# A change to a kernel

A Trainium2 kernel in Tile. Each change is traced through the code before it is run; then its result is given, and at the end why.

## The inputs

From the reference program:

~~~python
D_MODEL = 1024
BATCH = 1
SEQ = 512
DEPTH = 2
GRID_W = 64
CTX_LEN = 256
HEAD_DIM = 64
ROPE_THETA = 10000.0
Q_BLOCK = 128
RMS_EPS = 1e-6
H_A = 8
NOPE_A = 64
ROPE_A = 32
V_A = 64
Q_LORA = 384
KV_LORA = 256
H_B = 8
KV_B = 2
G_B = H_B // KV_B
AB_IN = Q_LORA + KV_LORA + ROPE_A + H_B * HEAD_DIM + 2 * KV_B * HEAD_DIM
AB_OUT = H_A * V_A + H_B * HEAD_DIM
H_C = 16
WIN_R = 8
WIN_C = 16
C_WIDTH = H_C * HEAD_DIM
N_GROUPS = 4
EXPERTS_PER_GROUP = 8
N_EXPERTS = N_GROUPS * EXPERTS_PER_GROUP
TOP_K = 2
D_EXPERT = 512
MOE_BLOCK = 128
N_EVEN = (DEPTH + 1) // 2
N_ODD = DEPTH // 2
RET_HEADS = 4
RET_HEAD_DIM = 128
RET_CHUNK = 128
DSA_HEADS = 8
DSA_HEAD_DIM = 64
DSA_PATTERNS = ((128, 1), (512, 4), (2048, 16))
DSA_BLOCK = 128
T5_BUCKETS = 32
T5_MAX_DIST = 2048
MLSTM_HEADS = 4
MLSTM_HEAD_DIM = 256
MLSTM_CHUNK = 128
MLSTM_CONV = 4
D_FF = 2816
FFN_CONV = 3
LN_EPS = 1e-5
DEEPNORM_ALPHA = (2.0 * DEPTH) ** 0.25
DEEPNORM_BETA = (8.0 * DEPTH) ** -0.25
N_ODD_2 = DEPTH // 2
def setup_inputs(seed=0):
    out = dict(first_inputs(seed))
    for name, value in second_inputs(seed + 1).items():
        if name != "x":
            out[name + "_2"] = value
    return out
def setup_inputs(seed=0):
    import zlib
    import numpy as np
    out = dict(_drawn_inputs(seed))
    spreads = {}
    factors = {'norm_mix': 2.919,
     'mla_q_norm': 5.634,
     'mla_kv_norm': 3.095,
     'gqa_q_norm': 6.619,
     'gqa_k_norm': 6.248,
     'na_rpb': 8.0,
     'moe_b_rg': 8.0,
     'moe_b_re': 4.073,
     'rel_bias_2': 6.45,
     'odd_conv_w_2': 5.348,
     'ffn_conv_b_2': 8.0}
    for name, (base, spread) in spreads.items():
        noise = np.random.default_rng([zlib.crc32(name.encode()), seed]).standard_normal(out[name].shape)
        drawn = base * np.exp(spread * noise) if base else spread * noise
        out[name] = __import__('jax').numpy.asarray(drawn.astype(out[name].dtype))
    for name, factor in factors.items():
        out[name] = (out[name] * factor).astype(out[name].dtype)
    return out
~~~

## The kernel

This version passes the check below. Parts that the changes do not touch are left out, as marked.

~~~python
import math
from contextlib import ExitStack, contextmanager
import numpy as np
import concourse.bass as bass
from concourse import mybir
F32 = mybir.dt.float32
F32R = mybir.dt.float32r
BF = mybir.dt.bfloat16
I32 = mybir.dt.int32
U32 = mybir.dt.uint32
AF = mybir.ActivationFunctionType
ALU = mybir.AluOpType
AX = mybir.AxisListType
PSUM = bass.MemoryType.PSUM
DRAM = bass.MemoryType.DRAM
P = 128
D = 1024
S = 512
CTX = 256
GW = 64
GR = 8
NE = 32
DE = 512
DFF = 2816
EPS = 1e-6
LNE = 1e-5
ALPHA = (2.0 * 2) ** 0.25
# ... lines 28 to 33 stand in the diff
    return ap.bitcast(F32)
class Pinned:
    def __init__(self, tc, eng):
        self.tc, self.eng = tc, eng
    def __getattr__(self, name):
        fn = getattr(self.eng, name)
        def call(*a, **k):
            return self.tc.keep_in_program_order(fn(*a, **k))
        return call
class InOrder:
    def __init__(self, tc, nc):
        self.nc = nc
# ... lines 46 to 49 left out
class Ker:
    def __init__(self, tc, I, C, out, es):
        self.tc, self.nc, self.I, self.C, self.out = tc, tc.nc, I, C, out
# ... lines 53 to 57 left out
        self.dr = es.enter_context(self.pool(name="dr", bufs=1, space=DRAM))
        self.xp = es.enter_context(self.pool(name="xp", bufs=1))
        self.ident = self.const("ident", [P, P])
# ... lines 61 to 74 left out
    def banks(self):
        if not self.p8:
            self.p8 = self.es.enter_context(self.pool(name="p8", bufs=8, space=PSUM))
        return self.p8
    def pool(self, **k):
        if k.get("space") is not DRAM:
            k["reuse_waits"] = "tile"
        return self.tc.tile_pool(**k)
    def pad(self, es, n, side=None):
        self.npad = getattr(self, "npad", 0) + 1
        es.enter_context(self.pool(name=f"pad{self.npad}", bufs=1, side=side)).tile([P, n // 4], F32, name="pad")
    def const(self, name, shape, pool=None, dt=F32, tag=None):
        t = (pool or self.cp).tile(shape, dt, name=f"c_{name}", tag=tag or f"c_{name}", bufs=1)
        self.nc.scalar.dma_start(t, self.C[name])
        return t
    def rows(self, pool, ap, n, tag, bufs=None, eng=None):
# ... lines 91 to 111 left out
    def wchunk(self, src, pool=None, new=False, raw=None):
        if self.pre and not new:
            return self.pre.pop(0)
        if raw is None:
            raw = self.wraw(src)
        w = (pool or self.hlp).tile([P, 2] + list(src.shape[1:]), F32R, name="wh", tag="wh")
        hi, lo = w[:, 0], w[:, 1]
        keep = self.tc.keep_in_program_order if new else (lambda i: i)
        keep(self.nc.scalar.copy(hi, raw))
        keep((self.lo_eng or self.nc.vector).tensor_sub(lo, raw, f(hi)))
        return hi, lo
# ... lines 123 to 137 left out
    def dense_t(self, feat, tiles, w, evac, ps, pool, loads=None):
        ws = {}
        pre, n = self.hlp, self.nh + len(self.pre)
        with ExitStack() as es:
# ... lines 142 to 147 left out
            late = len(self.pre) == 4
            chunks(0)
            if not late:
                chunks(4)
            self.tiles_t(feat, tiles, ws, evac, ps, pool, loads, late and (lambda: chunks(4)))
    def tiles_t(self, feat, tiles, ws, evac, ps, pool, loads, more):
# ... lines 154 to 156 left out
        def half(t, c0):
            a = ps.tile([P, 512], F32, name="acc", tag="b")
            for k in range(8):
                hi, lo = ws[c0, k // 2 * 2]
                self.mm3(a, h[t][0][:, k, :], h[t][1][:, k, :], hi[:, k % 2, :], lo[:, k % 2, :], k == 0, k == 7)
            evac(t, c0, 512, a)
        tiles = list(tiles)
# ... lines 164 to 166 left out
        for grp in [tiles[:2]] + [[t] for t in tiles[2:]]:
# ... lines 168 to 171 left out
            if more:
                more()
                more = None
# ... lines 175 to 177 left out
    def warm(self, ps, src, n):
        a = ps.tile([P, 512], F32, name="warm", tag="b")
        for _ in range(n):
            self.tc.keep_in_program_order(self.nc.tensor.matmul(a, self.ident, src, start=True, stop=True))
    def split(self, hi, lo, src):
        self.nc.scalar.copy(hi, src)
        self.nc.vector.tensor_sub(lo, src, f(hi))
    def mm3(self, ps, ah, al, bh, bl, first, last):
        mm = self.nc.tensor.matmul
        mm(ps, ah, bh, start=first, stop=False)
        mm(ps, ah, bl, start=False, stop=False)
        mm(ps, al, bh, start=False, stop=last)
    def dense_s(self, hh, hl, tiles, w, K, groups, evac, ps, ck=2, lead=None, fill=()):
        KT = K // P
        fill = iter(fill)
        late = []
        def done(*a):
            late.append(evac(*a))
            while len(late) > 1:
                r = late.pop(0)
                if r:
                    r()
        for gi, grp in enumerate(groups):
            if not (lead and gi == 0):
                acc = {(c0, t): ps.tile([P, 512], F32, name="acc", tag="b") for (c0, n) in grp for t in tiles}
            def part(c0, n, t, k0, hi, lo):
                for k in range(hi.shape[1]):
                    kk = k0 + k
                    self.mm3(acc[c0, t][:, :n], hh[:, kk, t * P:(t + 1) * P], hl[:, kk, t * P:(t + 1) * P],
                             hi[:, k, :], lo[:, k, :], kk == 0, kk == KT - 1)
            def load(c0, n, k0, kn):
                return self.wchunk(w[k0 * P:(k0 + kn) * P, c0:c0 + n].rearrange("(k p) f -> p k f", p=P))
            if lead and gi == 0:
                ws = [(c0, n, k0, *load(c0, n, k0, min(ck, KT - k0))) for (c0, n) in grp for k0 in range(0, KT, ck)]
                acc = {}
                for t in tiles:
                    lead(t)
                    for (c0, n) in grp:
                        acc[c0, t] = ps.tile([P, 512], F32, name="acc", tag="b")
                        for (c1, n, k0, hi, lo) in ws:
                            if c1 == c0:
                                part(c0, n, t, k0, hi, lo)
                        done(t, c0, n, acc[c0, t][:, :n])
                continue
            for k0 in range(0, KT, ck):
                kn = min(ck, KT - k0)
                ws = []
                for (c0, n) in grp:
                    hi, lo = load(c0, n, k0, kn)
                    ws.append((c0, n, hi, lo))
                    if k0 + kn < KT:
                        for t in tiles:
                            part(c0, n, t, k0, hi, lo)
                        next(fill, lambda: None)()
                if k0 + kn == KT:
                    for t in tiles:
                        for (c0, n, hi, lo) in ws:
                            part(c0, n, t, k0, hi, lo)
                            done(t, c0, n, acc[c0, t][:, :n])
        if late[0]:
            late[0]()
    def dense_w(self, hh, hl, segs, w, K, cols, evac, ps, lead=0, part=None, step=None):
        KT = K // P
# ... lines 241 to 243 left out
        def prod(a, ws, at):
            for k in range(KT):
                self.mm3(a, ws[0][:, k, :], ws[1][:, k, :], at(hh[:, k]), at(hl[:, k]), k == 0, k == KT - 1)
# ... lines 247 to 260 left out
    def rstd(self, dst, src, inv_n, eps):
        nc = self.nc
        nc.scalar.activation(dst, src, AF.Sqrt, bias=self.eps[eps], scale=inv_n)
        nc.vector.reciprocal(dst, dst)
    def to_feat(self, src, hh, hl, t, ps, nk=8, k0=0, perm=None):
# ... lines 266 to 277 left out
        nc.scalar.activation(h if junk is None else junk, x, AF.Square, accum_out=ss)
# ... lines 279 to 293 left out
    def ada(self):
        nc = self.nc
        I = self.I
# ... lines 297 to 303 left out
    def ada_block(self, l, b, ap, ps, tag="b"):
        for p in self.ada_pieces(l, b, ap, ps, tag):
            p()
    def ada_pieces(self, l, b, ap, ps, tag, keep=None):
# ... lines 308 to 310 left out
        def tile(k):
            if k == 0:
                g["a"] = ps.tile([P, 512], F32, name="ad", tag=tag, bufs=3 if tag == "pt" else None)
                g["b"] = ap.tile([P, 512], F32, name="adab", tag="adab", bufs=1)
                nc.gpsimd.memset(g["b"], 0.0)
                for who in range(2):
                    nc.gpsimd.dma_start(self.quarters(g["b"], who), self.I["b_ada"][l, c0:c0 + 2048].rearrange("(j n) -> j n", j=4))
            for half in range(2):
                raw = self.wraw(self.I["w_ada"][l, k * P:(k + 1) * P, c0 + half * 1024:c0 + half * 1024 + 1024])
                for q in range(2):
                    j = half * 2 + q
                    nc.tensor.matmul(g["a"][j * 32:j * 32 + 32, :], self.ada_c[:, k, :], raw[:, q * 512:q * 512 + 512],
                                     start=k == 0, stop=k == 7)
            if k == 7:
                nc.vector.tensor_add(g["b"], g["b"], g["a"])
                if keep is not None:
                    keep.append(g["b"])
                    return
                for who in range(2):
                    nc.gpsimd.dma_start(self.mod[l, who, c0:c0 + 2048].rearrange("(j n) -> j n", j=4), self.quarters(g["b"], who))
# ... lines 331 to 333 left out
    def mod_rows(self, pool, l, who, i, tag, bufs=None, eng=None):
# ... lines 335 to 353 left out
    def spread2(self, pool, src, ps, tag, r0=0):
# ... lines 355 to 392 left out
    def attend(self, pool, pss, ps, groups, width, qw, fill=(), perm=None, pbufs=8, obufs=1, tbufs=3, ahead=1, sw=1024, sign=1.0):
        nc = self.nc
        fill = iter(fill)
# ... lines 396 to 435 left out
        for gi in range(len(groups) + ahead):
# ... lines 437 to 442 left out
            na, nb, i, j = len(a), len(b), 0, 0
# ... lines 444 to 467 left out
        self.nc.vector.tensor_reduce(nm, s, AX.X, ALU.max, negate=True)
    def mixer_ab(self, xO, begin=None):
        nc, tc, I = self.nc, self.tc, self.I
        NT = 6
        R = range(NT)
# ... lines 473 to 475 left out
        with ExitStack() as eo:
# ... lines 477 to 480 left out
            ea, ec = ExitStack(), ExitStack()
# ... lines 482 to 485 left out
            with ExitStack() as e3:
# ... lines 487 to 536 left out
                def evac(t, c0, n, acc):
                    dst = pA[:, t, c0:c0 + n] if c0 < 672 else pB[:, t, c0 - 672:c0 - 672 + n]
# ... lines 539 to 556 left out
                def latent(t):
                    for g0, gn in ((0, 3), (3, 2)):
# ... lines 559 to 561 left out
                        tmp = pc.tile([P, 3, P], F32, name="tmp", tag="tmp", bufs=2)
# ... lines 563 to 565 left out
                self.dense_s(hh, hl, R, I["ab_w_in"][0], D, [[(672, 384)], [(1056, 384)]], evac, ps,
                             fill=[lambda t=t: latent(t) for t in R])
# ... lines 568 to 602 left out
            with ExitStack() as e3:
# ... lines 604 to 687 left out
                early, late, ada = [], [], []
                tables = [self.rpb_tables(pp), self.dil_bias(pp, lambda: ps.tile([P, 512], F32, name="pt", tag="pt", bufs=3))]
                for t in R:
                    early += prep(t)
                    late += heads(t)
# ... lines 693 to 699 left out
                for i, p in enumerate(late):
                    steps[36 + i * 12 // len(late)].append(p)
# ... lines 702 to 707 left out
            sc = begin() if begin else None
            with ExitStack() as e1:
                pp = e1.enter_context(self.pool(name="abp", bufs=1))
                ps = e1.enter_context(self.pool(name="abps6", bufs=3, space=PSUM))
                self.pad(e1, 192, "right")
                self.weights(e1, 8, 0, "right")
                G = []
                def loads():
# ... lines 716 to 721 left out
                    if sc:
                        sc["loads"]()
                self.dense_t(lambda t, hh, hl: self.split(hh, hl, OT[:, :, t * P:(t + 1) * P]), R, I["ab_w_out"][0],
                             self.resid(pp, xO, lambda t: G[t >= 2], sc), ps, pp, loads)
        return sc
    def resid(self, pool, xO, G, sc=None):
        nc = self.nc
        def evac(t, c0, n, acc):
            tmp = pool.tile([P, 512], F32, name="rtmp", tag="rtmp", bufs=2)
            nc.vector.tensor_mul(tmp[:, :n], acc, G(t)[:, c0:c0 + n])
            nc.vector.tensor_add(xO[:, t, c0:c0 + n], xO[:, t, c0:c0 + n], tmp[:, :n])
            if sc and c0 + n == D:
                sc["tile"](t)
        return evac
    def scores(self, es, l, xO, t0, nt, who_of):
        nc, tc, I = self.nc, self.tc, self.I
        v = nc.vector
        T = nt * P
# ... lines 740 to 743 left out
        ps = es.enter_context(self.pool(name=f"mps{l}", bufs=3, space=PSUM))
        pl = es.enter_context(self.pool(name=f"mpl{l}", bufs=1, space=PSUM))
        hD = self.dr.tile([T, D], F32, name=f"hD{l}")
# ... lines 747 to 753 left out
        E = pk.tile([P, 2, nt, NE], BF, name="E")
        cb = pk.tile([P, nt, NE], BF, name="cb")
        r = pk.tile([P, 2, nt], F32, name="r")
        tri, one = (ph.tile([P, P], BF, name=n) for n in ("tri", "one"))
        gt = ph.tile([P, 4, nt], F32, name="gt")
        gx = ph.tile([P, nt, 4], F32, name="gx")
        Rm = ph.tile([P, 2, nt, P], BF, name="Rm")
        wp = pk.tile([P, 2, nt, 3], BF, name="wp")
        K = dict(E=E, cb=cb, r=r, wp=wp)
        C = {}
        def loads():
# ... lines 765 to 769 left out
            for w in who[::-1]:
                for i, x in enumerate(AB[w]):
                    nc.sync.dma_start(x, self.mod[l, w, (4 - i) * D:(5 - i) * D].partition_broadcast(P))
                v.scalar_tensor_tensor(AB[w][0], AB[w][0], 1.0, gn, ALU.add, ALU.mult)
            K["aid"] = self.const(f"aid{nt}", [P, 2, nt, 2], pk)
            C["desc"] = self.const("desc32", [P, NE], ph)
            C["iota"] = self.const("iota128", [P, P], ph)
            trf = self.const("tri", [P, P], ph)
            v.tensor_copy(tri, trf)
            nc.gpsimd.memset(one, 1.0)
        def tile(t):
            w = who_of(t)
            h = ph.tile([P, D], F32, name="mh", tag="mh", bufs=2)
            self.rms_mod_by(xO[:, t0 + t, :], AB[w][0], AB[w][1], h, hTs[t % 2].rearrange("p k t -> p (k t)"), 8)
            nc.scalar.dma_start(hD[t * P:(t + 1) * P, :], h)
            if t == nt - 1:
                self.warm(ps, xO[:, t0, 0:512], 5)
            hT = hTs[t % 2]
            for g in range(2):
                pt = ps.tile([P, 512], F32, name="pt", tag="b")
                for k in range(4):
                    nc.tensor.transpose(pt[:, k * P:(k + 1) * P], h[:, (g * 4 + k) * P:(g * 4 + k + 1) * P], self.ident)
                (nc.vector.tensor_copy if g else nc.scalar.copy)(
                    hT[:, g * 4:g * 4 + 4, :], pt.rearrange("p (k t) -> p k t", t=P))
            for k in range(8):
                nc.tensor.matmul(lgp[:, t, :], hT[:, k, :], wr[:, k, :], start=k == 0, stop=k == 7)
            if t == nt - 1:
                self.warm(ps, xO[:, t0, 0:512], 2)
            if t in ends:
                pick(ends[t], t + 1)
        ends = {nt - 3: 0, nt - 1: nt - 2}
        def pick(a, b):
# ... lines 802 to 804 left out
            def b3(ap, m):
                return ap.unsqueeze(2).broadcast_to([P, n, m])
            def row(ap, m):
                return ap.unsqueeze(1).broadcast_to([P, n, m])
# ... lines 809 to 812 left out
            v.reduce_max(gm, gl, axis=AX.X)
            def first_max(e, vals, mx, m):
# ... lines 815 to 817 left out
                v.reduce_max(x, e, axis=AX.X)
# ... lines 819 to 822 left out
            v.tensor_scalar(pen, og, -1.0, -NEG, ALU.add, ALU.mult)
            em = T3("em", NE)
            v.tensor_add(em.rearrange("p t (g e) -> p t g e", e=8), el.rearrange("p t (g e) -> p t g e", e=8),
                         pen.unsqueeze(3).broadcast_to([P, n, 4, 8]))
            v.reduce_max(m1, em, axis=AX.X)
            E0, E1 = E[:, 0, a:b], E[:, 1, a:b]
            first_max(E0, em, m1, NE)
            W = [self.marks(ph, E0, K["aid"][:, 0, a:b])]
            v.scalar_tensor_tensor(em, E0, 2 * NEG, em, ALU.mult, ALU.add)
            v.reduce_max(m2, em, axis=AX.X)
            first_max(E1, em, m2, NE)
            W.append(self.marks(ph, E1, K["aid"][:, 1, a:b]))
# ... lines 835 to 837 left out
            for t in range(a, b):
                for u in range(t):
                    nc.tensor.matmul(rv[:, t - a, :], one, cb[:, u, :], start=u == 0, stop=False)
                nc.tensor.matmul(rv[:, t - a, :], tri, cb[:, t, :], start=t == 0, stop=True)
            for k, e in enumerate((E0, E1)):
                tmp = T3("rtm", NE)
                v.tensor_mul(tmp, e, rv)
                v.reduce_sum(r[:, k, a:b], tmp, axis=AX.X)
                self.ranked(Rm[:, k, a:b], r[:, k, a:b], C["iota"])
                self.lists(sl, Rm[:, k, a:b], W[k], a == 0 and k == 0, b == nt and k == 1)
            v.tensor_sub(gx[:, a:b], gl, b3(gm, 4))
        def weights(wl):
# ... lines 850 to 853 left out
            keep(v.reduce_sum(gs, gx, axis=AX.X))
            keep(v.tensor_sub(m2, m2, m1))
            nc.scalar.activation(m2, m2, AF.Exp)
            v.scalar_tensor_tensor(gs, m2, 1.0, gs, ALU.add, ALU.mult)
# ... lines 858 to 860 left out
            for i in range(3):
                v.tensor_copy(wp[:, :, :, i], w)
                if i < 2:
                    v.tensor_sub(w, w, wp[:, :, :, i])
            sw = ps.tile([P, 512], F32, name="swp", tag="b")[:, :NE]
            for k in range(2):
                self.lists(sw, Rm[:, k], self.marks(ph, E[:, k], wp[:, k]), k == 0, k == 1)
                if k == 0:
                    self.warm(ps, xO[:, t0, 0:512], 1)
            v.tensor_copy(wl, sw)
        return dict(K=K, hD=hD, es=es, keep=keep, loads=loads, tile=tile, weights=weights, sl=sl)
    def marks(self, pool, sel, val):
        n, m, c = sel.shape[1], sel.shape[2], val.shape[2]
        W = pool.tile([P, n, c, m], BF, name="Wm", tag=f"Wm{n}{c}{m}", bufs=2 if n * c < 12 or m < NE else 1)
        (self.nc.vector if c > 2 else self.nc.gpsimd).tensor_tensor(W, sel.unsqueeze(2).broadcast_to([P, n, c, m]),
                                     val.unsqueeze(3).broadcast_to([P, n, c, m]), ALU.mult)
        return W
    def ranked(self, R, r, iota):
        n = r.shape[1]
        self.nc.vector.tensor_tensor(R, iota.unsqueeze(1).broadcast_to([P, n, P]), r.unsqueeze(2).broadcast_to([P, n, P]),
                                     ALU.is_equal)
    def lists(self, acc, R, W, first, last):
        n, c = W.shape[1], W.shape[2]
        for t in range(n):
            for i in range(c):
                self.nc.tensor.matmul(acc, R[:, t, :], W[:, t, i, :], start=first and t + i == 0,
                                      stop=last and (t, i) == (n - 1, c - 1))
    def places(self, acc, tix):
        self.nc.vector.tensor_scalar(tix, acc, BIG, None, ALU.add)
        self.nc.vector.tensor_scalar(tix, tix, 1, None, ALU.arith_shift_right)
    def both(self, dst, src, ps, off=None, ctx=None):
        n = src.shape[1]
        d = ps.tile([P, 512], F32, name="bth", tag="b")[:, :2 * n].rearrange("p (h n) -> p h n", h=2)
        for h in range(2):
            for r in (0, 64):
                self.nc.tensor.matmul(d[r:r + 64, h], self.ident[:, h * 64:h * 64 + 64], src, start=True, stop=True)
        if off is None:
            self.nc.vector.tensor_copy(dst, d)
        else:
            self.nc.vector.tensor_scalar(dst, d, 2.0, off, ALU.mult, ALU.add)
            if ctx is not None:
                self.nc.vector.tensor_scalar(ctx, d, 2.0 * CTX - BIG, None, ALU.is_lt)
    def moe(self, l, xO, t0, nt, who_of, sc=None, then=()):
        nc, tc, I = self.nc, self.tc, self.I
        T = nt * P
        if sc is None:
            sc = self.scores(ExitStack(), l, xO, t0, nt, who_of)
            sc["loads"]()
            for t in range(nt):
                sc["tile"](t)
        hD = sc["hD"]
        Y = self.dr.tile([2 * T, D], F32, name=f"Y{l}")
        tix = self.cp.tile([P, NE + NOB], I32, name="tix", tag="tix")
        eid = self.cp.tile([P, NOB + 1], I32, name="eid", tag="eid")
        with ExitStack() as e1:
            self.ahead(e1, MRING, first=8 if l else 0)
            pw = e1.enter_context(self.pool(name=f"mw{l}", bufs=1))
            wl = pw.tile([P, 2, NE + NOB], F32, name="wl")
            idx = pw.tile([P, 2, NE + NOB], I32, name="idx")
# ... lines 920 to 925 stand in the diff
                self.places(sc["sl"], tix[:, :NE])
                nc.vector.tensor_copy(slf, sc["sl"])
                sc["weights"](wlf)
# ... lines 929 to 935 stand in the diff
            ws = sorted({who_of(t) for t in range(nt)}, reverse=True)
            src = self.rows_of(pg, [self.mod[l, w, 5 * D:6 * D] for w in ws] + ([I["norm_final"]] if l else []), "gsrc")
            def gains():
                if l:
# ... lines 940 to 946 stand in the diff
                self.gain = self.spread2(px, src, ps, "gain", 0 if l else 8)
                if l == 0:
                    self.dgain = self.spread2(px, src, ps, "dgain")
                    nc.vector.tensor_sub(self.dgain, self.dgain, self.gain)
            xo = xg[NE % 3]
            slots = idx[:, :, NE:NE + 1], (wl[:, :, NE:NE + 1], None if l else ctx[:, :, NE:NE + 1]), Y, T, px, ps
            def overflow():
                nov = nc.values_load(eid[0:1, NOB:NOB + 1], min_val=0, max_val=NOB)
                ev = nc.sync.value_load(eid[0:1, 0:1], min_val=0, max_val=NE - 1)
                self.n = RING - 1
                with tc.If(nov > 0):
                    w = self.ex_load_w(l, ev)
# ... lines 959 to 965 stand in the diff
            gains()
            self.n = RING + 11
            with tc.If(nov > 1):
                with tc.For_i(1, nov, 1):
                    for a, w0 in ((tix, NE), (idx[:, 0], NE), (idx[:, 1], NE), (eid, 0), (wl[:, 0], NE), (wl[:, 1], NE),
                                  *([] if l else [(ctx[:, 0], NE), (ctx[:, 1], NE)])):
                        sh = px.tile([P, NOB - 1], a.dtype, name="sh", tag="sh")
                        nc.vector.tensor_copy(sh, a[:, w0 + 1:w0 + NOB])
                        nc.vector.tensor_copy(a[:, w0:w0 + NOB - 1], sh)
                    self.ex_load(tix[:, NE:NE + 1], xo, hD, T)
                    ev = nc.sync.value_load(eid[0:1, 0:1], min_val=0, max_val=NE - 1)
                    self.ex_block(self.ex_load_w(l, ev), xo, slots, px, ps)
        def finish(es, ps):
            es.enter_context(e3)
            py = es.enter_context(self.pool(name=f"my{l}", bufs=4, side="right"))
            y = {}
            if l:
                self.spare = lambda: pg.tile([P, D], F32, name="xg2", tag="xg2")
            def load(t):
                y[t] = py.tile([P, 2, D], F32, name="yp", tag="yp")
                self.nc.sync.dma_start(y[t], Y[2 * t * P:2 * (t + 1) * P, :].rearrange("(p k) d -> p k d", k=2))
            def add(t):
                a, x = y[t][:, 0, :], xO[:, t0 + t, :]
                self.nc.vector.tensor_add(a, a, y[t][:, 1, :])
                self.nc.vector.tensor_add(x, x, a)
# ... lines 991 to 1004 stand in the diff
            cn = ps.tile([P, 512], F32, name="cnp", tag="b")
# ... lines 1006 to 1012 stand in the diff
            v.tensor_scalar(nb, nb, -1.0, 0.0, ALU.add, ALU.max)
            nbw = T2("nbw", P, BF, NE)
            v.tensor_copy(nbw, nb.broadcast_to([NE, P]))
            tri2 = T2("tri2", 2 * NE, BF, NE)
            v.tensor_copy(tri2[:, 0:NE], tri[:NE, :NE])
            v.tensor_add(tri2[:, NE:], tri[:NE, :NE], self.ident[:NE, :NE])
            t_["nbw"], t_["tri2"] = nbw, tri2
        def blocks():
            asc = t_["iota"][:, :NOB]
            oc = ps.tile([P, 512], F32, name="ocp", tag="b")
            nc.tensor.matmul(oc[:, :2 * NE], t_["nbw"], t_["tri2"], start=True, stop=True)
            ov = T2("ov", 2 * NE)
            v.tensor_copy(ov, oc[:, :2 * NE])
            ge = px.tile([P, NOB, NE], F32, name="ge", tag="ge", bufs=1)
            v.tensor_tensor(ge, ov[:, NE:].unsqueeze(1).broadcast_to([P, NOB, NE]),
                            asc.unsqueeze(2).broadcast_to([P, NOB, NE]), ALU.is_le)
            ef = T2("ef", NOB)
# ... lines 1030 to 1042 stand in the diff
                v.tensor_copy(bl, ii)
                v.scalar_tensor_tensor(rm, bl, float(-P), hi, ALU.mult, ALU.add)
                v.tensor_scalar(neg, hi, 0.0, -1000.0, ALU.is_lt, ALU.mult)
                v.tensor_add(bl, bl, og)
                v.tensor_add(bl, bl, neg)
                W2 = px.tile([P, nt, NOB], F32, name="W2", tag="W2", bufs=1)
                v.tensor_tensor(W2, asc.unsqueeze(1).broadcast_to([P, nt, NOB]), bl.unsqueeze(2).broadcast_to([P, nt, NOB]),
                                ALU.is_equal)
                R2 = px.tile([P, nt, P], BF, name="R2", tag=f"R2{k}", bufs=1)
                self.ranked(R2, rm, t_["iota"])
                t_[k] = R2, [self.marks(px, W2, val[:, k]) for val in (K["aid"], K["wp"])]
        def fill():
            so, sw = (ps.tile([P, 512], F32, name=n, tag="b")[:, :NOB] for n in ("sop", "swp"))
            for k in range(2):
                for acc, W in zip((so, sw), t_[k][1]):
                    self.lists(acc, t_[k][0], W, k == 0, k == 1)
            self.places(so, tix[:, NE:])
            for dst, acc, o in ((idx, so, off), (wl, sw, None)):
# ... lines 1061 to 1067 stand in the diff
    def ex_w(self, name, l, e):
        w = self.I[name]
        return w[l, e] if isinstance(e, int) else w[l, bass.ds(e, 1)].rearrange("o a b -> (o a) b")
    def ex_load_w(self, l, e):
        gu = [self.ex_w(n, l, e).rearrange("(p k) f -> p k f", p=P) for n in ("moe_w_gate", "moe_w_up")]
        d = self.ex_w("moe_w_down", l, e)
        gu = [[self.wraw(w[:, k:k + 2, :]) for w in gu] for k in (0, 2, 4, 6)]
# ... lines 1075 to 1082 stand in the diff
                c = (g * 4 + k) * P
                self.tc.keep_in_program_order(self.nc.tensor.transpose(pt[:, k * P:(k + 1) * P], xg[:, c:c + P], self.ident))
            (self.nc.vector.tensor_copy if g else self.nc.scalar.copy)(x[:, g * 4:g * 4 + 4, :], pt.rearrange("p (k t) -> p k t", t=P))
        return x
    def ex_in(self, a, w, x, h, ks):
        for k in ks:
            for j in range(2):
                self.mmo(a[j * 64:j * 64 + 64, :], x[:, k, h * 64:h * 64 + 64], w[0][k // 2][j][:, k % 2, :], start=k == 0, stop=k == 7)
    def ex_act(self, a, px):
        sg = px.tile([P, DE], F32, name="sg", tag="sg")
        for c in (slice(0, 256), slice(256, 512)):
            self.nc.scalar.activation(sg[64:, c], a[:64, c], AF.Silu)
            self.nc.vector.tensor_mul(sg[64:, c], sg[64:, c], a[64:, c])
        return sg
    def ex_out(self, w, sg, h, idx, wl, Y, T, px, ps):
        nc = self.nc
        pt = ps.tile([P, 512], F32, name="pt", tag="b")
        at = px.tile([P, 4, 64], F32, name="aT", tag="aT")
        for k in range(4):
            self.tc.keep_in_program_order(
                nc.tensor.transpose(pt[:, k * 64:k * 64 + 64], sg[64:, k * P:(k + 1) * P], self.ident[64:, 64:]))
        nc.vector.tensor_copy(at, pt[:, :256].rearrange("p (k t) -> p k t", k=4))
        acc = ps.tile([P, 512], F32, name="ea", tag="b")
        for k in range(4):
            for c in range(2):
                self.mmo(acc[c * 64:c * 64 + 64, :], at[:, k, :], w[1][k][:, c * 512:c * 512 + 512], start=k == 0, stop=k == 3)
        y = px.tile([P, 512], F32, name="ey", tag="ey")
        wl, ctx = wl
        gain = self.gain
        if ctx is not None:
            gain = y
            self.tc.keep_in_program_order(
                nc.vector.scalar_tensor_tensor(y, self.dgain, ctx[:, h], self.gain, ALU.mult, ALU.add))
        nc.vector.scalar_tensor_tensor(y, acc, wl[:, h], gain, ALU.mult, ALU.mult)
        nc.gpsimd.indirect_dma_start(Y.rearrange("t (h d) -> (t h) d", h=2), bass.IndirectOffsetOnAxis(ap=idx[:, h], axis=0), y, None,
                                     bounds_check=4 * T - 1, oob_is_err=False)
    def ex_rest(self, w, x, sg, out, px, ps):
        a = ps.tile([P, 512], F32, name="ea", tag="b")
        self.ex_in(a, w, x, 1, range(8))
# ... lines 1122 to 1134 stand in the diff
                self.ex_load(tix[:, e + 2:e + 3], xg[(e + 2) % 3], hD, T)
            if e + 1 < NE:
                w1 = self.ex_load_w(l, e + 1)
            else:
                over = overflow()
            self.ex_in(a, w, x, 0, range(2, 5))
            if e + 1 < NE:
                x1 = self.ex_x(xg[(e + 1) % 3], px, ps)
            self.ex_in(a, w, x, 0, range(5, 8))
            sg = self.ex_act(a, px)
# ... lines 1145 to 1167 stand in the diff
        nc = self.nc
        self.U = U = self.dr.tile([2, 8, 16, 504], F32, name="U")
        rp = pool.tile([P, 8, 31], F32, name="rp")
        for r in range(8):
            nc.sync.dma_start(rp[r * 16:(r + 1) * 16], self.I["na_rpb"][0, :, 7 - r:15 - r, :])
        def write():
            for m, (a, b) in enumerate(((-8, 8), (-15, 16))):
                u = pool.tile([P, 63, 8], F32, name="u", tag="u", bufs=2)
                nc.gpsimd.memset(u, -NEG)
                nc.vector.tensor_scalar(u[:, a + 31:b + 31, :], rp[:, :, a + 15:b + 15].rearrange("p r c -> p c r"), -1.0, None, ALU.mult)
                nc.gpsimd.dma_start(U[m].rearrange("r h j -> (r h) j"), u.rearrange("p c r -> p (c r)"))
# ... lines 1179 to 1188 left out
    def mixer_na(self, xO, begin=None, finish=None):
        nc, tc, I = self.nc, self.tc, self.I
# ... lines 1191 to 1199 left out
        with ExitStack() as e1:
            ph = e1.enter_context(self.pool(name="nah", bufs=1))
            OB = ph.tile([P, 4, 512], F32, name="naO")
            OA = xO[:, 0:2, :].rearrange("p a (b n) -> p (a b) n", n=512)
            with ExitStack() as e2:
# ... lines 1205 to 1208 left out
                flip = self.const("flipc", [P, P], pp)
                vs, bank = {}, [None]
                def values(g, tiles):
                    kw = {}
                    def one(t):
# ... lines 1214 to 1218 left out
                        for k in range(8):
                            hi, lo = kw["w"][k // 4]
                            self.mm3(a[:, :256], hh[:, k, t * P:(t + 1) * P], hl[:, k, t * P:(t + 1) * P],
                                     hi[:, k % 4, :], lo[:, k % 4, :], k == 0, k == 7)
                        (self.nc.scalar.copy if t % 2 else self.nc.vector.tensor_copy)(vs[g][:, t, :], a[:, :256])
                    return [lambda t=t: one(t) for t in tiles]
                with ExitStack() as e3:
                    ps = e3.enter_context(self.pool(name="naps", bufs=8, space=PSUM))
                    nA, parts, sel = self.nmod
                    load, add = finish(e3, ps) if finish else (None, None)
                    pn = e3.enter_context(self.pool(name="nan", bufs=1, side="right"))
                    with self.pinned():
                        self.table(AF.Sqrt)
                        for t in range(4 if add else 0):
# ... lines 1233 to 1243 left out
                        def scale(t):
                            self.nc.vector.reciprocal(ss[t], ss[t])
                            self.nc.vector.scalar_tensor_tensor(hs[t], xO[:, t, :], ss[t], A[1 if t < 2 else 0], ALU.mult, ALU.mult)
                        def turn(t, g):
# ... lines 1248 to 1250 left out
                            for k in range(g, g + 4):
                                o = pt[:, (k - g) * P:(k - g + 1) * P]
                                self.nc.tensor.matmul(o, parts, sel[:, 16 * w + k:16 * w + k + 1].broadcast_to([96, P]), start=True, stop=False)
                                self.nc.tensor.matmul(o, hs[t][:, k * P:(k + 1) * P], self.ident, start=False, stop=True)
# ... lines 1255 to 1257 left out
                        for t in range(NT + 2):
                            if add and t < NT:
                                junk[t] = add(t)
                                if 0 < t < 3:
                                    load(t + 3)
                            if add and t == 0:
# ... lines 1264 to 1279 left out
                pss = e2.enter_context(self.pool(name="nas", bufs=2, space=PSUM))
                ps = e2.enter_context(self.pool(name="naps3", bufs=1, space=PSUM))
# ... lines 1282 to 1313 left out
                def table(hg):
# ... lines 1315 to 1317 left out
                    def gl(m, c0, c1, kw, n, dst):
                        u = U[m, 0, hg, 0:1]
                        src = bass.AP(u.tensor, u.offset + (16 + kw + c0) * 8, [[8, c1 - c0], [16 * 504, 8], [1, n]])
                        nc.scalar.dma_start(t[c0 * 8:c1 * 8, dst:dst + n], src)
# ... lines 1322 to 1327 left out
                def group(hg, half):
                    e, i = hg // 2, hg % 2
                    main = 64 * i
                    def unit(qt):
# ... lines 1332 to 1334 left out
                        def score(s, nm):
# ... lines 1336 to 1338 left out
                            for dst, c0, n in ((b, 0, 256), (b + 256, 256 + kl[0] * P, nl)):
                                for j, q in enumerate((h, l)):
                                    nc.tensor.matmul(s[:, dst:dst + n], q[:, qt * P:(qt + 1) * P], k[:, c0:c0 + n],
                                                     start=j == 0, stop=j == 1)
                            mc = self.sm.tile([P, 1], F32, name="mc")
                            nc.vector.tensor_reduce(mc, s[:, b:b + 256], AX.X, ALU.min)
# ... lines 1345 to 1351 left out
                    def col(k):
                        def at(u):
                            kl = KEYS[half * 2 + u]
                            return 256 + kl.index(k) * P if k in kl else 512
                        return at
                    def val(t):
                        return lambda: vs[hg // 4][:, t, (hg % 4) * 64:(hg % 4) * 64 + 64]
                    return dict(units=[unit(half * 2), unit(half * 2 + 1)], main=main, out=out, n=640,
                                keys=[(lambda u, k=k: k * P, val(k)) for k in range(2)] +
                                     [(col(k), val(2 + k)) for k in range(half, half + 3)])
                for p in project(0):
                    p()
                fill = []
                for e in range(8):
# ... lines 1366 to 1369 left out
                    fill += ps_ + [None] * (8 - len(ps_))
                self.attend(pg, pss, ps, [group(hg, half) for hg in range(16) for half in range(2)], 640, 256, fill,
                            perm=flip, ahead=2, sign=-1.0)
            sc = begin() if begin else None
            with ExitStack() as e2:
# ... lines 1375 to 1377 left out
                ps = e2.enter_context(self.pool(name="naps4", bufs=3, space=PSUM))
                G = []
                def loads():
                    G.append(self.mod_rows(po, 1, 0, 2, "gl", eng=nc.sync))
                    if sc:
                        sc["loads"]()
# ... lines 1384 to 1386 left out
                self.dense_t(feat2, range(4), I["na_w_out"][0], self.resid(po, xO[:, 2:6, :], lambda t: G[0], sc), ps, po, loads)
        return sc
    def final_norm(self, es, xO, hh, hl, ps, finish):
        nc, tc = self.nc, self.tc
        xD = self.dr.tile([S, D], F32, name="xD")
        load, add = finish(es, ps)
# ... lines 1393 to 1399 left out
        def scale(t):
# ... lines 1401 to 1403 left out
            dst = xD.rearrange("(r c) d -> c r d", c=GW)[t * 16:(t + 1) * 16]
# ... lines 1405 to 1464 left out
    def even_mixer(self, xO, normed=False, finish=None):
        nc, tc, I = self.nc, self.tc, self.I
        w = I["even_w_in_2"][0]
        Bd = self.Bd
        with ExitStack() as e1:
            OT = xO[:, 4:6, :].rearrange("p a (b n) -> p (a b) n", n=512)
            with ExitStack() as e2:
# ... lines 1472 to 1479 left out
                with ExitStack() as e3:
# ... lines 1481 to 1487 left out
                    def evr(t, c0, n, a):
                        av = a.rearrange("p (h d) -> p h d", d=P)
                        r = ph.tile([P, 4, P], F32, name="rr", tag="rr", bufs=2)
                        tm = ph.tile([P, 4, 64], F32, name="rm", tag="rm", bufs=2)
# ... lines 1492 to 1498 left out
                        tm = ph.tile([P, 4, 64], F32, name="rm", tag="rm", bufs=2)
                        nc.vector.tensor_mul(tm, x2, cb)
                        nc.vector.tensor_add(r[:, :, 64:128], r[:, :, 64:128], tm)
                        def flip():
# ... lines 1503 to 1505 left out
                            dst = qr if c0 == 0 else kr
# ... lines 1507 to 1565 left out
                with ExitStack() as e3:
# ... lines 1567 to 1618 left out
                    fill = [[] for _ in range(32)]
# ... lines 1620 to 1652 left out
    def conv_ffn(self, l, xO, dst=None):
        nc, tc, I = self.nc, self.tc, self.I
# ... lines 1655 to 1703 left out
    def odd_mixer(self, xO):
        nc, tc, I = self.nc, self.tc, self.I
        w = I["odd_w_in_2"][0]
        v_ = nc.vector
        with ExitStack() as e1:
# ... lines 1709 to 1711 left out
            with ExitStack() as e2:
# ... lines 1713 to 1802 left out
                with ExitStack() as e3:
# ... lines 1804 to 1807 left out
                    for h in range(4):
                        a = ps.tile([P, 512], F32, name="nb", tag="b")
                        nc.tensor.matmul(a, selh[:, h, :], nM, start=True, stop=True)
                        nb = pt_.tile([P, 512], F32, name="nbs", tag="nbs")
                        nc.scalar.copy(nb, a)
                        pT = pt_.tile([P, 4, 512], F32, name="pmT", tag="pmT")
                        for jt in range(4):
                            n = 512 - jt * P
                            E = pt_.tile([P, 512], F32, name="E", tag="E", bufs=3)
# ... lines 1817 to 1841 left out
    def program(self, stop):
# ... lines 1843 to 1848 left out
        def fin(finish, nt):
            with ExitStack() as es:
                load, add = finish(es, es.enter_context(self.pool(name="tfs", bufs=8, space=PSUM)))
# ... lines 1852 to 1905 left out
        sc = self.mixer_ab(xO, lambda: self.scores(ExitStack(), *to0))
# ... lines 1907 to 1911 left out
        sc = self.mixer_na(xO, lambda: self.scores(ExitStack(), *to1), finish)
# ... lines 1913 to 1917 left out
def consts():
# ... lines 1919 to 1921 left out
    tok = np.arange(S)
# ... lines 1923 to 1931 left out
    for nt in (4, 6):
# ... lines 1933 to 1936 left out
    c["iota128"] = np.tile(np.arange(P, dtype=f4), (P, 1))
# ... lines 1938 to 1950 left out
    mult = (n <= 128) * 1.0 + (n % 4 == 0) + (n % 16 == 0)
# ... lines 1952 to 1968 left out
def build(tc, I, C, out, stop=None):
    with ExitStack() as es:
        K = Ker(tc, I, C, out, es)
        K.program(stop)
def kernel(**inputs):
# ... lines 1974 to 1977 left out
    arrays, I, C = {}, {}, {}
    for group, dst, src in (("in", I, layout(inputs)), ("const", C, consts())):
        for name, a in src.items():
            key = f"{group}_{name}_dram"
            arrays[key] = a
            dst[name] = nc.dram_tensor(key, a.shape, mybir.dt.from_np(a.dtype), kind="ExternalInput").ap()
# ... lines 1984 to 1988 left out
~~~

## The check

Each version is built for the chip and then run in the instruction-level simulator with its race detector on. The run must end, and the outputs must be finite and agree with the reference within bounds. A version can fail by a data race, a semaphore race, a deadlock, NaN or inf, wrong values, a read of memory that it has not written, or a refusal by the build. The simulator fills memory that was never written with NaN and refuses most reads of bytes that still belong to an earlier tile. Tile gives a tile its slot at its first write; tiles of one tag take their slots in the order in which the code first writes them, while other ready work may be reordered; a deadlock over slots is found when the kernel is built. The race detector takes semaphore waits and drains, with what follows from them, as order. Queue order serves between TensorE's matmuls and transposes, except in the row-tile case below; on another engine it does not order a compute instruction's write after an earlier compute instruction's read, whatever the distance. It also counts as data races, when nothing orders them, two engines on one PSUM bank and 32-partition quadrant, reads included; two matmuls from different row tiles of one tiling mode into one bank and quadrant; and two Pool instructions in which different Q7 cores both read or both write the same 16 partitions, the cores being counted from each operand's start partition. A wait on an engine's compute instruction covers its earlier compute instructions. Most reads of SBUF or PSUM bytes last written under another tensor's name are refused, padding included.

## Change 1, to the kernel above

~~~diff
--- before.py
+++ after.py
@@ -28,6 +28,7 @@
 BIG = 65536.0
 NEG = -1.0e30
 NOB = 12
+TWO = 3
 RING = 4
 MRING = 28
 def f(ap):
@@ -920,6 +921,8 @@
             slf, wlf = (pw.tile([P, NE], F32, name=n) for n in ("slf", "wlf"))
             off = pw.tile([P, 1], F32, name="off")
             ctx = None if l else pw.tile([P, 2, NE + NOB], F32, name="ctx")
+            two = dict(tix=pw.tile([P, NE], I32, name="tix2"), idx=pw.tile([P, 2, NE], I32, name="idx2"),
+                       wl=pw.tile([P, 2, NE], F32, name="wl2"), ctx=None if l else pw.tile([P, 2, NE], F32, name="ctx2"))
             for h in range(2):
                 nc.gpsimd.memset(off[h * 64:h * 64 + 64], 2 * BIG + h)
             with sc["es"]:
@@ -929,7 +932,7 @@
             e3 = sc["keep"]
             pg = e3.enter_context(self.pool(name=f"mg{l}", bufs=1, side="right"))
             px = e1.enter_context(self.pool(name=f"mx{l}", bufs=2, side="right"))
-            ps = e1.enter_context(self.pool(name=f"mqs{l}", bufs=8, space=PSUM))
+            ps = e1.enter_context(self.pool(name=f"mqs{l}", bufs=6, space=PSUM))
             xg = [pg.tile([P, D], F32, name=f"xg{i}", tag=f"xg{i}") for i in range(3)]
             for g in xg:
                 nc.gpsimd.memset(g, 0.0)
@@ -940,7 +943,7 @@
                     self.gfin = self.spread(pg, src, 8, ps, "xg1")
                 else:
                     self.nA = {w: self.spread(pg, self.nmod[0], 16 * w + 8, ps, f"xg{i}") for i, w in enumerate(ws)}
-            past = self.past(nt, sc["K"], idx, tix, wl, eid, px, ps, off, ctx)
+            past = self.past(nt, sc["K"], idx, tix, wl, eid, px, ps, off, ctx, two)
             def first():
                 self.both(idx[:, :, :NE], slf, ps, off, None if l else ctx[:, :, :NE])
                 self.both(wl[:, :, :NE], wlf, ps)
@@ -959,7 +962,7 @@
                 self.n = -1
                 self.raws = [self.wraw(s) for s in then]
                 return nov, w
-            nov, w = self.experts(l, tix, idx, wl, ctx, xg, hD, Y, T, px, ps,
+            nov, w = self.experts(l, tix, idx, wl, ctx, two, xg, hD, Y, T, px, ps,
                                   [first] + past + ([] if l else [self.shift_scale]), overflow)
             with tc.If(nov > 0):
                 self.ex_block(w, xo, slots, px, ps, nc.values_load(tix[64:65, NE:NE + 1], min_val=0, max_val=int(BIG)))
@@ -991,14 +994,28 @@
                 return y[t][:, 1, :]
             return load, add
         return finish
-    def past(self, nt, K, idx, tix, wl, eid, px, ps, off, ctx):
+    def past(self, nt, K, idx, tix, wl, eid, px, ps, off, ctx, two):
         nc = self.nc
         v = nc.vector
         def T2(name, n, dt=F32, p=P):
             return px.tile([p, n], dt, name=name, tag=name, bufs=1)
         t_ = {}
+        def second():
+            t_["iota"], t_["tri"] = self.const("iota128", [P, P], px), self.const("tri", [P, P], px)
+            so, sw = (ps.tile([P, 512], F32, name=n, tag="b")[:, :NE] for n in ("so2", "sw2"))
+            for k in range(2):
+                rm = T2(f"rm{k}", nt)
+                v.tensor_scalar(rm, K["r"][:, k], float(-P), None, ALU.add)
+                R2 = px.tile([P, nt, P], BF, name="R2", tag=f"R2{k}", bufs=1)
+                self.ranked(R2, rm, t_["iota"])
+                for acc, val in ((so, K["aid"]), (sw, K["wp"])):
+                    self.lists(acc, R2, self.marks(px, K["E"][:, k], val[:, k]), k == 0, k == 1)
+            self.places(so, two["tix"])
+            for dst, acc, o in ((two["idx"], so, off), (two["wl"], sw, None)):
+                t = T2("ovs2", NE)
+                v.tensor_copy(t, acc)
+                self.both(dst, t, ps, o, two["ctx"] if o is not None else None)
         def count():
-            t_["iota"], t_["tri"] = self.const("iota128", [P, P], px), self.const("tri", [P, P], px)
             tri = t_["tri"]
             one = T2("one", 1, BF)
             v.memset(one, 1.0)
@@ -1006,7 +1023,9 @@
             for t in range(nt):
                 nc.tensor.matmul(cn[:NE, 0:1], K["cb"][:, t, :], one, start=t == 0, stop=t == nt - 1)
             nb, nbi = T2("nb", 1, F32, NE), T2("nbi", 1, I32, NE)
-            v.tensor_scalar(nb, cn[:NE, 0:1], float(P - 1), None, ALU.add)
+            v.reduce_sum(nb, self.ident[:NE, TWO:NE], axis=AX.X)
+            v.scalar_tensor_tensor(nb, nb, float(-P), cn[:NE, 0:1], ALU.mult, ALU.add)
+            v.tensor_scalar(nb, nb, float(P - 1), None, ALU.add)
             v.tensor_copy(nbi, nb)
             v.tensor_scalar(nbi, nbi, 7, None, ALU.arith_shift_right)
             v.tensor_copy(nb, nbi)
@@ -1030,13 +1049,19 @@
             v.reduce_sum(ef, ge, axis=AX.X)
             v.tensor_scalar(eid[:, :NOB], ef, float(NE - 1), None, ALU.min)
             v.tensor_copy(eid[:, NOB:NOB + 1], ov[:, 2 * NE - 1:2 * NE])
+            late = T2("late", NE)
+            v.tensor_scalar(late, t_["iota"][:, :NE], float(TWO), None, ALU.is_ge)
             for k in range(2):
+                tmp = px.tile([P, nt, NE], F32, name="ptmp", tag="ptmp", bufs=1)
+                hi, bl, rm, neg = (T2(f"{n}{k}", nt) for n in ("hi", "bl", "rm", "ng"))
+                v.tensor_mul(tmp, K["E"][:, k], late.unsqueeze(1).broadcast_to([P, nt, NE]))
+                v.reduce_sum(hi, tmp, axis=AX.X)
+                v.tensor_scalar(hi, hi, 1.0, float(-P), ALU.add, ALU.mult)
+                v.tensor_add(hi, hi, K["r"][:, k])
                 tmp = px.tile([P, nt, NE], F32, name="ptmp", tag="ptmp", bufs=1)
                 v.tensor_mul(tmp, K["E"][:, k], ov[:, :NE].unsqueeze(1).broadcast_to([P, nt, NE]))
                 og = T2(f"os{k}", nt)
                 v.reduce_sum(og, tmp, axis=AX.X)
-                hi, bl, rm, neg = (T2(f"{n}{k}", nt) for n in ("hi", "bl", "rm", "ng"))
-                v.tensor_scalar(hi, K["r"][:, k], float(-P), None, ALU.add)
                 ii = T2(f"ii{k}", nt, I32)
                 v.tensor_copy(ii, hi)
                 v.tensor_scalar(ii, ii, 7, None, ALU.arith_shift_right)
@@ -1061,7 +1086,7 @@
                 t = T2("ovs", NOB)
                 v.tensor_copy(t, acc)
                 self.both(dst[:, :, NE:], t, ps, o, ctx[:, :, NE:] if ctx is not None and o is not None else None)
-        return [count, blocks, fill]
+        return [second, count, blocks, fill]
     def ex_load(self, tix, xg, hD, T):
         self.nc.gpsimd.indirect_dma_start(xg, None, hD, bass.IndirectOffsetOnAxis(ap=tix, axis=0),
                                           bounds_check=T - 1, oob_is_err=False)
@@ -1075,8 +1100,9 @@
         return gu, [self.wraw(d[k * P:(k + 1) * P, :]) for k in range(4)]
     def mmo(self, *a, **k):
         self.tc.keep_in_program_order(self.nc.tensor.matmul(*a, **k))
-    def ex_x(self, xg, px, ps):
-        x = px.tile([P, 8, P], F32, name="xT", tag="xT")
+    def ex_x(self, xg, px, ps, x=None):
+        if x is None:
+            x = px.tile([P, 8, P], F32, name="xT", tag="xT")
         for g in range(2):
             pt = ps.tile([P, 512], F32, name="pt", tag="b")
             for k in range(4):
@@ -1122,13 +1148,13 @@
         sg2 = self.ex_act(a, px)
         self.ex_out(w, sg, 0, *out)
         self.ex_out(w, sg2, 1, *out)
-    def experts(self, l, tix, idx, wl, ctx, xg, hD, Y, T, px, ps, past, overflow):
+    def experts(self, l, tix, idx, wl, ctx, two, xg, hD, Y, T, px, ps, past, overflow):
         nc = self.nc
         for e in range(2):
             self.ex_load(tix[:, e:e + 1], xg[e % 3], hD, T)
         x = self.ex_x(xg[0], px, ps)
         w = self.ex_load_w(l, 0)
-        a = ps.tile([P, 512], F32, name="ea", tag="b")
+        a = ps.tile([P, 512], F32, name="ea", tag="ea", bufs=2)
         self.ex_in(a, w, x, 0, range(2))
         for e in range(NE):
             if e + 2 <= NE:
@@ -1145,23 +1171,31 @@
             if e < len(past):
                 past[e]()
             if e + 1 < NE:
-                a = ps.tile([P, 512], F32, name="ea", tag="b")
+                a = ps.tile([P, 512], F32, name="ea", tag="ea", bufs=2)
                 self.ex_in(a, w1, x1, 0, range(2))
             out = idx[:, :, e:e + 1], (wl[:, :, e:e + 1], None if l else ctx[:, :, e:e + 1]), Y, T, px, ps
             more = nc.values_load(tix[64:65, e:e + 1], min_val=0, max_val=int(BIG))
-            self.ex_arms(more, w, x, sg, out, px, ps)
+            def second():
+                tok = two["tix"][:, e:e + 1]
+                with self.tc.If(nc.values_load(tok[0:1], min_val=0, max_val=int(BIG)) < T):
+                    at = [q if q is None else q[:, :, e:e + 1] for q in (two["idx"], two["wl"], two["ctx"])]
+                    self.ex_block(w, xg[e % 3], (at[0], at[1:], Y, T, px, ps), px, ps,
+                                  nc.values_load(tok[64:65], min_val=0, max_val=int(BIG)), x)
+            self.ex_arms(more, w, x, sg, out, px, ps, second if e >= TWO else None)
             w, x = w1, x1
         return over
-    def ex_block(self, w, xg, out, px, ps, more=None):
-        x = self.ex_x(xg, px, ps)
+    def ex_block(self, w, xg, out, px, ps, more=None, x=None):
+        x = self.ex_x(xg, px, ps, x)
         a = ps.tile([P, 512], F32, name="ea", tag="b")
         self.ex_in(a, w, x, 0, range(8))
         self.ex_arms(more, w, x, self.ex_act(a, px), out, px, ps)
-    def ex_arms(self, more, w, x, sg, out, px, ps):
+    def ex_arms(self, more, w, x, sg, out, px, ps, then=None):
         if more is None:
             return self.ex_rest(w, x, sg, out, px, ps)
         with self.tc.If(more < out[3]) as many:
             self.ex_rest(w, x, sg, out, px, ps)
+            if then:
+                then()
         with many.Else():
             self.ex_out(w, sg, 0, *out)
     def rpb_tables(self, pool):
~~~

### Trace

1. The hunks, in order.
- Constant: `TWO = 3`.
- `moe` tiles: `two` adds int32 `tix2` [128,32] and `idx2` [128,2,32], and fp32 `wl2`, plus `ctx2` when l is 0. All are in `pw`.
- `moe` PSUM: pool `mqs` goes from 8 to 6 bufs.
- `moe` calls: `past` and `experts` receive `two`.
- `past`: a new step `second` fills `two`. It uses tags `rm{k}`, `R2{k}`, `ovs2`, the marks tags and banks of tag "b".
- `count`: the overflow count subtracts 128 for experts from TWO on.
- `blocks`: `late` shifts the rank by one more block for those experts.
- The list becomes `[second, count, blocks, fill]`.
- `ex_x`: an optional destination `x`.
- `experts`: `a` moves to tag "ea" with 2 bufs, and a closure `second` is added.
- `ex_block` and `ex_arms`: extra arguments `x` and `then`.

2. PSUM space. Tag "b" holds 6 banks and tag "ea" holds 2, so 8 banks of 2 KiB make 16 KiB, the whole PSUM of a partition. The "ea" names in `ex_rest`, `ex_block` and `ex_out` still carry `tag="b"`. The total equals the former one.

3. Can the slots lock? The next expert's `a` is first written before `ex_arms` and read by `ex_act` in the next trip. It stays live while the arms run. With its own tag, at e=3 the tile for expert 4 takes one "ea" slot, while the tile of expert 3 was finished by `sg = self.ex_act(a, px)`. Inside the arm, `ex_rest` and the second block take short-lived "b" banks. No "b" bank must outlive the arm for `a`, so two "ea" slots suffice.

4. Is `two` written before its first read? The call is `if e < len(past): past[e]()` with list `[first, second, count, blocks, fill, ...]`. So `first` runs at e=0 and `second` at e=1, ahead of `count` at e=2. The reads begin with `second if e >= TWO`, at e=3. `places` writes all of `tix2`, while `both` writes both halves of `idx2`, `wl2` and `ctx2`, partitions 0-63 and 64-127 each. Every read has a writer under the same name.

5. Operands of the new step. `so2` and `sw2` are separate banks, so interleaving their accumulation groups clears nobody's bits: the Trainium skill's PSUM page limits what a first matmul clears to its own bank and quadrants. `both` takes a third "b" bank, 3 of 6. `marks` reads SBUF tensors only, so the GpSimd branch touches no PSUM. `scalar_tensor_tensor(nb, nb, float(-P), cn[:NE, 0:1], ...)` has a single PSUM tensor input, which is legal on VectorE. `t_["iota"]` and `t_["tri"]` are set at e=1 before `count` and `blocks` read them.

6. Reuse of `rm{k}` and `R2{k}`, both bufs=1. `second` finishes using them by its `lists`; `blocks` at e=3 writes new tiles of those tags, of which `fill` reads the `R2{k}` ones at e=4. The order of first writes matches the code, so the single slot turns over properly.

7. Arithmetic of the counts. Row p of `self.ident[:NE, TWO:NE]` sums to 1 for p from 3 to 31 and to 0 for 0 to 2. An expert 5 with 200 tokens gives 200-128+127 = 199, then 199>>7 = 1, then max(1-1, 0) = 0 overflow blocks. Expert 1 with 200 gives 327>>7 = 2, so 1 block. In `blocks`, `hi` = (late+1)·(-128)+r: rank 140 on expert 5 gives -116, so it is left out of the lists of overflow; on expert 1 it gives 12. In the new `second`, `rm` = r-128 puts rank 140 at slot 12 of expert 5's second list. Each rank from 128 to 255 of a late expert therefore depends solely on the new second block.

8. What does that second block compute? The closure has
`tok = two["tix"][:, e:e + 1]`, then `If(values_load(tok[0:1]...) < T)`, then
`self.ex_block(w, xg[e % 3], (at[0], at[1:], Y, T, px, ps), px, ps, ..., x)`.
Its operands `idx2` and `wl2` are those of the second list. The tokens must be in `xg[e % 3]`: who gathered them there?

9. Writers of `xg[e % 3]`, at e=5, slot 2. The trip e=3 issued `self.ex_load(tix[:, e + 2:e + 3], xg[(e + 2) % 3], hD, T)`, which is column 5 of the first list into `xg[2]`. The trip e=5 loads column 7 into `xg[1]`; `xg[2]` is next loaded at e=6 for expert 8. No `ex_load` names `two["tix"]`: the closure is printed whole, as is `ex_block`, which goes straight to `x = self.ex_x(xg, px, ps, x)`. `ex_x` only transposes `xg` into `x`. By contrast, the overflow loop calls `self.ex_load(tix[:, NE:NE + 1], xo, hD, T)` before its own `ex_block`. `tok` serves the two conditions alone.

10. Consequence. For expert 5, `ex_x` transposes the first 128 tokens again, and `ex_out` scatters expert outputs of those tokens, scaled by the second list's weights, to the `Y` rows of ranks 128 to 255. These are finite, since `xg` is memset and then gathered, and legally written. The final `add` sums those rows into `xO`. The values belong to other tokens.

11. Does any late expert exceed 128 tokens? At l=0, T=768 with 2 choices makes 1536 assignments, an average of 48 per expert. Routing, however, picks one group (`pen` excludes the others), and groups may be skewed. If one group takes most tokens, its 8 experts average up to 192. Even group 0 has experts 3 to 7 late. The existence of `NOB = 12` overflow blocks points the same way. The exact counts cannot be formed from the printed lines, but at least one second block is very likely.

12. The rest. Rewriting `x` inside the arm follows `ex_rest`'s reads of it, and Tile tracks those dependencies within the block; `w, x = w1, x1` takes the other "xT" slot afterward. `w` stays the same tile set through the arm. For l=1, `at[1:]` is `[wl2 slice, None]`, which `wl, ctx = wl` unpacks. `many.Else()` still directly follows its `If`. None of these adds an unordered access.

13. Weighing. Building and ordering show no fault in the printed lines. The missing gather into `xg[e % 3]` gives wrong expert outputs for every late expert with more than 128 tokens, on every schedule. It is neither a race nor an unwritten read, so the forecast is finite but wrong values; the remaining doubt is whether the drawn routing triggers a second block.

Verdict before the run: it gives wrong values (chance of passing: 5 in 100).

### Result

The version deadlocked.

~~~text
DeadlockException: Deadlock detected!
Tile sg_6777 (needed by I-6733, BassTileConditionalBlock from kernel.py::1180) is waiting for a slot of tag 'sg' (without tag= or offset=, a tile's tag is its name) of pool 'mx0' (bufs=2); only 1 of that tag's slots is held (by sg_6558), but this control-flow block can't start until as many are free as its body uses.
If the tiles on a line above must be live at the same time, raise bufs= for their tag or give some of them another tag.
  line 2019, in kernel: with _tile.TileContext(nc) as tc:
~~~

## Trying a fix

The message says that the block of line 1180, the inner `If` of `second`, needs tile sg_6777 of tag 'sg' in 'mx0' with bufs=2, while sg_6558 holds one slot. Its body needs two: `ex_block` takes one `sg` in `ex_act`, and the nested `ex_rest` takes `sg2` while the first still awaits `ex_out`. The held tile is the loop's `sg`, which the outer arms read and keep. So 1 + 2 = 3 against 2. `then()` in `ex_arms` set it off. A repair must save one slot; the finished `sg` can be refilled, as `x` is already, without SBUF space, which bufs=3 would take. Step 9 found a second fault: `xg[e % 3]` is never gathered with `tok`, so that load is added.

~~~diff
--- before.py
+++ after.py
@@ -1115,6 +1115,7 @@
             for j in range(2):
                 self.mmo(a[j * 64:j * 64 + 64, :], x[:, k, h * 64:h * 64 + 64], w[0][k // 2][j][:, k % 2, :], start=k == 0, stop=k == 7)
-    def ex_act(self, a, px):
-        sg = px.tile([P, DE], F32, name="sg", tag="sg")
+    def ex_act(self, a, px, sg=None):
+        if sg is None:
+            sg = px.tile([P, DE], F32, name="sg", tag="sg")
         for c in (slice(0, 256), slice(256, 512)):
             self.nc.scalar.activation(sg[64:, c], a[:64, c], AF.Silu)
@@ -1179,15 +1180,16 @@
                 tok = two["tix"][:, e:e + 1]
                 with self.tc.If(nc.values_load(tok[0:1], min_val=0, max_val=int(BIG)) < T):
+                    self.ex_load(tok, xg[e % 3], hD, T)
                     at = [q if q is None else q[:, :, e:e + 1] for q in (two["idx"], two["wl"], two["ctx"])]
                     self.ex_block(w, xg[e % 3], (at[0], at[1:], Y, T, px, ps), px, ps,
-                                  nc.values_load(tok[64:65], min_val=0, max_val=int(BIG)), x)
+                                  nc.values_load(tok[64:65], min_val=0, max_val=int(BIG)), x, sg)
             self.ex_arms(more, w, x, sg, out, px, ps, second if e >= TWO else None)
             w, x = w1, x1
         return over
-    def ex_block(self, w, xg, out, px, ps, more=None, x=None):
+    def ex_block(self, w, xg, out, px, ps, more=None, x=None, sg=None):
         x = self.ex_x(xg, px, ps, x)
         a = ps.tile([P, 512], F32, name="ea", tag="b")
         self.ex_in(a, w, x, 0, range(8))
-        self.ex_arms(more, w, x, self.ex_act(a, px), out, px, ps)
+        self.ex_arms(more, w, x, self.ex_act(a, px, sg), out, px, ps)
     def ex_arms(self, more, w, x, sg, out, px, ps, then=None):
         if more is None:
~~~

The inner block now needs one new `sg` slot, for its nested `sg2`; with the loop's tile held that makes two of two once the outer `sg2` is released, which the message shows happens. The refill follows the first half's reads in `ex_out`, and Tile orders it. The gather supplies the second list's tokens and adds no tile. Risks are a slot shortage of tag "b" inside the nested blocks, or another fault in left-out lines; success is somewhat likelier than not. Chance of passing: 66 in 100.

The patched version passed the check.

The patched version builds and passes the check, which bears out the slot count; it was not run on a chip. It cures the fault and keeps the second block inside the arm. It gives up a fresh tile for that block: its `ex_act` must wait for the last reads of the loop's `sg`. Raising `bufs` for tag `sg` is another place, if space allows. The added gather ran only together with the slot repair, so no run shows its effect alone.

## Why change 1 failed

The deciding rule is in the message, which gives it for the inner block: this control-flow block can't start until as many slots of tag `sg` are free as its body uses, here two. A tile that the other arm also reads, here in `self.ex_out(w, sg, 0, *out)` under `with many.Else():`, stays held throughout the taken arm. The message names the holder only as sg_6558; that it is the loop's `sg` is read from the code. Before the change the arm wrote one `sg2` and opened no further block, so one held plus one needed was two.

On a chip. The build stops while the instructions are being ordered, so no program exists and nothing reaches a chip.

The trace in hindsight. Step 3 was incomplete. It asked "Can the slots lock?" but counted only PSUM; its ending, "two "ea" slots suffice", holds for that tag alone. Step 12 went on to `xT` and `w`, and no step counted `sg`, though `sg = px.tile([P, DE], F32, name="sg", tag="sg")` and pool `mx` with `bufs=2` are printed. Step 13's "Building and ordering show no fault" is therefore false, and its forecast of finite but wrong values missed, because the build refused the version.

Steps 8 to 10 found a separate fault that is visible in the code. The patched version adds `self.ex_load(tok, xg[e % 3], hD, T)`, so it does not have it. Its effect on values was not run, because the build stopped first. Step 11's routing estimate likewise was not tested.

To carry over. When a change nests another block inside an arm of a conditional, take every pool tag of which tiles that the nested body does not use are held from outside, including those the other arm reads; add to them all the tiles of that tag that the nested body uses, and compare the sum with `bufs`.
